# A change to a kernel

A Trainium2 kernel in Tile for eight cores. Each change is traced through the code before it is run; then its result is given, and at the end why.

## The inputs

From the reference program:

~~~python
D_MODEL = 2048
BATCH = 1
SEQ = 256
DEPTH = 1
A_HEADS = 16
A_HEAD_DIM = 128
A_PATTERNS = ((128, 1), (512, 4), (2048, 16))
A_BLOCK = 128
A_WIDTH = A_HEADS * A_HEAD_DIM
B_HEADS = 16
Q_LORA = 512
KV_LORA = 512
QK_NOPE = 128
QK_ROPE = 64
V_HEAD = 128
ROPE_THETA = 10000.0
Q_BLOCK = 128
N_KEYS = 128
N_EXPERTS = N_KEYS * N_KEYS
PEER_HEADS = 8
PEER_QDIM = 256
PEER_TOPK = 16
PEER_CHUNK = 128
LN_EPS = 1e-5
RMS_EPS = 1e-6
ALPHA = (2.0 * DEPTH) ** 0.25
BETA = (8.0 * DEPTH) ** -0.25
NEG = -1e30
IN_SIZES = (A_WIDTH, A_WIDTH, A_WIDTH, Q_LORA, KV_LORA, QK_ROPE, 2 * D_MODEL)
IN_WIDTH = sum(IN_SIZES)
IN_SPLITS = tuple(int(v) for v in np.cumsum(IN_SIZES)[:-1])
kernel_name = 'hybrid_dilated_mla_peer_deepnorm'
~~~

The reference program's inputs, by name, type and shape, before any split over the cores:

~~~text
x: bfloat16 [1, 256, 2048]
w_in: bfloat16 [1, 2048, 11328]
b_gates: bfloat16 [1, 4096]
a_w_out: bfloat16 [1, 2048, 2048]
mla_q_norm: bfloat16 [1, 512]
mla_w_uq: bfloat16 [1, 512, 3072]
mla_kv_norm: bfloat16 [1, 512]
mla_w_ukv: bfloat16 [1, 512, 4096]
mla_w_out: bfloat16 [1, 2048, 2048]
w_out: bfloat16 [1, 2048, 2048]
ln1_g: bfloat16 [1, 2048]
ln1_b: bfloat16 [1, 2048]
peer_w_query: bfloat16 [1, 2048, 2048]
peer_sub_keys_1: bfloat16 [1, 128, 128]
peer_sub_keys_2: bfloat16 [1, 128, 128]
peer_expert_down: bfloat16 [1, 16384, 2048]
peer_expert_up: bfloat16 [1, 16384, 2048]
ln2_g: bfloat16 [1, 2048]
ln2_b: bfloat16 [1, 2048]
~~~

## The kernel

This version passes the check below.

~~~python
import math
import ml_dtypes
import numpy as np
import concourse.bass as bass
import concourse.tile as tile
from concourse import mybir
F32 = mybir.dt.float32
BF = mybir.dt.bfloat16
F16 = mybir.dt.float16
U16 = mybir.dt.uint16
ALU = mybir.AluOpType
AF = mybir.ActivationFunctionType
AX = mybir.AxisListType
GROUPS = [list(range(8))]
ALPHA = 2.0 ** 0.25
KB = 1024
_CORES = ("core_a", "core_b", "hbm")
def input_shard_spec():
    return {
        "a_w_out": (None, None, _CORES),
        "mla_w_uq": (None, None, _CORES),
        "mla_w_ukv": (None, None, _CORES),
        "mla_w_out": (None, None, _CORES),
        "w_out": (None, _CORES, None),
        "peer_w_query": (None, None, _CORES),
        "peer_expert_down": (None, _CORES, None),
        "peer_expert_up": (None, _CORES, None),
    }
def _alibi_tables():
    out = np.zeros((8, 128, 2, 2, 384), dtype=ml_dtypes.bfloat16)
    i = np.arange(256)[:, None]
    j = np.arange(256)[None, :]
    d = i - j
    cnt = ((d >= 0) & (d <= 128)).astype(np.float64)
    cnt += (d >= 0) & (d % 4 == 0)
    cnt += (d >= 0) & (d % 16 == 0)
    for head in range(16):
        slope = 2.0 ** (-8.0 * (head + 1) / 16)
        val = np.where(cnt > 0, -slope * d + np.log(np.maximum(cnt, 0.5)), -1e30)
        hi = val.astype(ml_dtypes.bfloat16)
        lo = np.where(cnt > 0, val - hi.astype(np.float64), 0.0).astype(ml_dtypes.bfloat16)
        for part, m in enumerate((hi, lo)):
            out[head // 2, :, part, head % 2, 0:128] = m[0:128, 0:128]
            out[head // 2, :, part, head % 2, 128:384] = m[128:256, :]
    return out.reshape(8, 128, 1536)
def _rope_table():
    half = 32
    inv = (np.float32(10000.0) ** (-np.arange(half, dtype=np.float32) / half)).astype(np.float32)
    ang = np.arange(256, dtype=np.float32)[:, None] * inv[None, :]
    c = np.cos(ang).T.astype(np.float32)
    s = np.sin(ang).T.astype(np.float32)
    swap = np.zeros((64, 64), np.float32)
    for m in range(64):
        swap[(m + 32) % 64, m] = 1.0
    return np.concatenate(
        [np.concatenate([c, c], 0), np.concatenate([-s, s], 0), swap], 1
    )
def kernel(tc: tile.TileContext, ins: dict, outs: list) -> None:
    nc = tc.nc
    v, sc, te, gp, sy = nc.vector, nc.scalar, nc.tensor, nc.gpsimd, nc.sync
    pid = sy.partition_id()
    pidv = v.partition_id()
    with (
        tc.sbuf_pool(name="arena", bufs=1) as ar,
        tc.sbuf_pool(name="small", bufs=1) as sm,
        tc.sbuf_pool(name="work", bufs=2) as wk,
        tc.psum_pool(name="pmm", bufs=4) as pmm,
        tc.psum_pool(name="plg", bufs=2) as plg,
        tc.psum_pool(name="ptp", bufs=2) as ptp,
    ):
        def at(off, shape, dt, name):
            return ar.tile(shape, dt, name=name, offset=int(off))
        bump = {"p": 36 * KB}
        slots = {}
        def early(shape, dt, name):
            size = int(np.prod(shape[1:])) * mybir.dt.size(dt)
            size = -(-size // 32) * 32
            t = at(bump["p"], shape, dt, name)
            bump["p"] += size
            assert bump["p"] <= 64 * KB, name
            return t
        def early2(shape, dt, name):
            n, offs = slots.setdefault(name, [0, []])
            if n < 2:
                offs.append(bump["p"])
                t = early(shape, dt, f"{name}{n}")
            else:
                t = at(offs[n % 2], shape, dt, f"{name}{n}")
            slots[name][0] += 1
            return t
        def rsqrt(y, x, tmp):
            I32 = mybir.dt.int32
            v.tensor_scalar(tmp.bitcast(I32), x.bitcast(I32), 1, None, op0=ALU.logical_shift_right)
            v.tensor_scalar(y.bitcast(I32), tmp.bitcast(I32), -1.0, 1597463007.0, op0=ALU.mult, op1=ALU.add)
            for _ in range(3):
                v.scalar_tensor_tensor(tmp, y, -0.5, y, op0=ALU.mult, op1=ALU.mult)
                v.tensor_tensor(tmp, tmp, x, op=ALU.mult)
                v.scalar_tensor_tensor(y, tmp, 1.5, y, op0=ALU.add, op1=ALU.mult)
        def mm(name="mm"):
            return pmm.tile([128, 512], F32, name="mm")
        def lg():
            return plg.tile([128, 512], F32, name="lg")
        def xchg(out, in_, **word):
            with tc.collective(replica_groups=GROUPS, shared_outs=[out], sems=1) as cc:
                (s,) = cc.sems
                cc.remote_dma_broadcast_einops(out, in_, remote_sem=s, **word)
                cc.wait_inc(s, 16, acquire=[out])
        class Group:
            def __init__(self, outs):
                self.block = tc.collective(replica_groups=GROUPS, shared_outs=[t[:] for t in outs], sems=len(outs))
                self.cc = self.block.__enter__()
                self.sems = list(self.cc.sems)
            def send(self, out, in_, **word):
                s = self.sems.pop(0)
                self.cc.remote_dma_broadcast_einops(out, in_, remote_sem=s, **word)
                self.cc.wait_inc(s, 16, acquire=[out])
            def close(self):
                self.block.__exit__(None, None, None)
        def load_rows(t, src):
            src = src.rearrange("(k p) c -> p k c", p=128)
            return [lambda k=k: sy.dma_start(out=t[:, k : k + 2], in_=src[:, k : k + 2]) for k in range(0, 16, 2)]
        stack = tc.manual_schedule(
            engines={mybir.EngineType.PE, mybir.EngineType.DVE, mybir.EngineType.Activation, mybir.EngineType.SP}
        )
        stack.__enter__()
        identf = sm.tile([128, 128], F32, name="identf")
        gp.memset(identf[:], 0.0)
        gp.affine_select(
            out=identf[:], in_=identf[:], compare_op=ALU.not_equal, fill=1.0, base=0,
            pattern=[[-1, 128]], channel_multiplier=1,
        )
        identb = sm.tile([128, 128], BF, name="identb")
        identh = sm.tile([128, 128], F16, name="identh")
        onesf = sm.tile([128, 128], F32, name="onesf")
        gp.memset(onesf[:], 1.0 / 2048)
        onesb = sm.tile([128, 2], BF, name="onesb")
        gp.memset(onesb[:], 1.0)
        cmask = sm.tile([128, 128], BF, name="cmask")
        gp.memset(cmask[:], 0.0)
        gp.affine_select(
            out=cmask[:], in_=cmask[:], compare_op=ALU.is_ge, fill=-1e30, base=0,
            pattern=[[-1, 128]], channel_multiplier=1,
        )
        iota16 = sm.tile([128, 16], F16, name="iota16")
        gp.iota(iota16[:], pattern=[[1, 16]], base=0, channel_multiplier=0, allow_small_or_imprecise_dtypes=True)
        xn = at(0, [128, 8, 512], BF, "xn")
        xs = ins["x"][0].rearrange("(c j) (a d) -> a j c d", j=32, a=4)
        for a in range(4):
            (sy if a % 2 == 0 else sc).dma_start(out=xn[32 * a : 32 * a + 32], in_=xs[a])
        w_in = ins["w_in"][0]
        def load_win(t, col, eng=sy):
            src = w_in[:, col].rearrange("(a b j q) c -> a q j b c", a=4, b=8, q=2)
            for a in range(4):
                for q in range(2):
                    eng.dma_start(out=t[32 * a : 32 * a + 32, :, q, :], in_=src[a, q])
        wc = at(96 * KB, [128, 8, 2, 128], BF, "wc")
        load_win(wc[:], bass.ds(pid * 128 + 6144, 128))
        wkr = at(100 * KB, [128, 8, 2, 64], BF, "wkr")
        wqk = [at((102 + 8 * m) * KB, [128, 8, 2, 256], BF, f"wqk{m}") for m in range(2)]
        wv = at(118 * KB, [128, 8, 2, 256], BF, "wv")
        wg = [at((126 + 8 * m) * KB, [128, 8, 2, 256], BF, f"wg{m}") for m in range(2)]
        vrow = sm.tile([4, 128], BF, name="vrow")
        nrow = sm.tile([8, 128], BF, name="nrow")
        gp.dma_start(out=nrow[0:4, :], in_=ins["mla_q_norm"][0].rearrange("(k p) -> k p", k=4))
        gp.dma_start(out=nrow[4:8, :], in_=ins["mla_kv_norm"][0].rearrange("(k p) -> k p", k=4))
        load_win(wkr[:], slice(7168, 7232), gp)
        load_win(wqk[0][:], bass.ds(pid * 256, 256))
        lrow = sm.tile([32, 256], BF, name="lrow")
        for n, nm in enumerate(("ln1_g", "ln1_b", "ln2_g", "ln2_b")):
            sy.dma_start(
                out=lrow[8 * n : 8 * n + 8, :].rearrange("b (a i) -> b a i", a=4),
                in_=ins[nm][0].rearrange("(a b i) -> b a i", a=4, b=8),
            )
        for hf in range(2):
            sy.dma_start(
                out=vrow[2 * hf : 2 + 2 * hf, :],
                in_=ins["b_gates"][0][bass.ds(pid * 256 + 2048 * hf, 256)].rearrange("(m p) -> m p", m=2),
            )
        load_win(wqk[1][:], bass.ds(pid * 256 + 2048, 256))
        load_win(wv[:], bass.ds(pid * 256 + 4096, 256))
        ed = ins["peer_expert_down"][0].rearrange("(e c j) (a d) -> e a j c d", c=4, j=32, a=4)
        EdT, nats = {}, {}
        def load_ed(et):
            nat = at((152, 156, 184, 188, 152, 156, 184, 188, 96, 118, 122, 152, 156, 184, 188, 96)[et] * KB, [128, 4, 512], BF, f"nat{et}")
            for a in range(4):
                sy.dma_start(out=nat[32 * a : 32 * a + 32], in_=ed[et, a])
            nats[et] = nat
        abias = at(149 * KB, [128, 1536], BF, "abias")
        ab_d = nc.inline_tensor(_alibi_tables(), name="c_alibi")
        sy.dma_start(out=abias[:], in_=ab_d[:][bass.ds(pid, 1)].rearrange("o p f -> (o p) f"))
        uq = at(142 * KB, [128, 4, 384], BF, "uq")
        sy.dma_start(out=uq[:], in_=ins["mla_w_uq"][0].rearrange("(k p) c -> p k c", p=128))
        rope_d = nc.inline_tensor(_rope_table(), name="c_rope")
        rope = early([64, 576], F32, "rope")
        sy.dma_start(out=rope[:], in_=rope_d[:])
        ropec, ropes, swp = rope[:, 0:256], rope[:, 256:512], rope[:, 512:576]
        krows = sm.tile([128, 2, 128], BF, name="krows")
        for m in range(2):
            sy.dma_start(out=krows[:, m, :], in_=ins[f"peer_sub_keys_{m + 1}"][0])
        load_ed(0)
        ukv = at(145 * KB, [128, 4, 512], BF, "ukv")
        sy.dma_start(out=ukv[:], in_=ins["mla_w_ukv"][0].rearrange("(k p) c -> p k c", p=128))
        load_win(wg[0][:], bass.ds(pid * 256 + 7232, 256))
        load_ed(1)
        load_win(wg[1][:], bass.ds(pid * 256 + 7232 + 2048, 256))
        awo = at(64 * KB, [128, 16, 256], BF, "awo")
        mwo = at(72 * KB, [128, 16, 256], BF, "mwo")
        wout = at(80 * KB, [128, 2, 2048], BF, "wout")
        wq = at(88 * KB, [128, 8, 2, 256], BF, "wq")
        wq_s = ins["peer_w_query"][0].rearrange("(a b j q) c -> a j b (q c)", a=4, b=8, q=2)
        first = load_rows(awo, ins["a_w_out"][0]) + load_rows(mwo, ins["mla_w_out"][0])
        after = {
            3: [
                lambda k=k, q=q: sy.dma_start(
                    out=wout[:, k, q : q + 512], in_=ins["w_out"][0][128 * k : 128 * k + 128, q : q + 512]
                )
                for q in range(0, 2048, 512)
                for k in range(2)
            ],
            5: [
                lambda a=a, b=b: sy.dma_start(
                    out=wq[32 * a : 32 * a + 32, b : b + 4].rearrange("p b q c -> p b (q c)"), in_=wq_s[a][:, b : b + 4]
                )
                for a in range(4)
                for b in range(0, 8, 4)
            ],
        }
        for f in first:
            f()
        load_ed(2)
        for f in after[3]:
            f()
        load_ed(3)
        chunks = {"n": 0, "limit": 9}
        def blocks(out, lo, src):
            v.transpose(
                out[:].rearrange("p b t q -> p b (t q)").bitcast(F32)[:, :, lo : lo + 32],
                src.bitcast(F32).rearrange("p (b j) -> p b j", j=32),
            )
        def tr_to(n):
            tr(max(0, n - chunks["n"]))
        def tr(n):
            for _ in range(n):
                et, c = divmod(chunks["n"], 4)
                if et >= chunks["limit"]:
                    return
                if c == 0:
                    EdT[et] = at(4 * et * KB, [128, 8, 128, 2], BF, f"EdT{et}")
                blocks(EdT[et], 32 * c, nats[et][:, c, :])
                chunks["n"] += 1
                if c == 3 and et < 4:
                    load_ed(et + 4)
                    for f in after.get(et + 4, ()):
                        f()
                    if et == 3:
                        for n in range(8, 11):
                            load_ed(n)
                elif c == 3 and et < 9:
                    load_ed(et + 7)
        xT = at(160 * KB, [128, 8, 256, 2], BF, "xT")
        for c in range(8):
            blocks(xT, 32 * c, xn[:, c, :])
        v.tensor_copy(identb[:], identf[:])
        vecs = sm.tile([128, 76], F32, name="vecs")
        pst = ptp.tile([128, 1024], BF, name="tp")
        te.transpose(pst[:, 0:8], nrow[:], identb[0:8, 0:8])
        v.tensor_copy(vecs[:, 68:76], pst[:, 0:8])
        gown = sm.tile([128, 1], F32, name="gown")
        v.tensor_copy(gown[:], vecs[:, bass.ds(pidv + 68, 1)])
        bgh = sm.tile([128, 4], F32, name="bgh")
        TILES = [(b, q) for b in range(8) for q in range(2)]
        def proj(out, w, lo, width):
            for n, (b, q) in enumerate(TILES):
                te.matmul(out, w[:, b, q, lo : lo + width], xT[:, b, :, q], start=n == 0, stop=n == 15)
        csend = early([128, 130], F32, "csend")
        ps = mm()
        proj(ps[:, 0:256], wc, 0, 128)
        sc.activation(csend[:, 0:128].bitcast(F16), ps[:, 0:256], AF.Identity, scale=gown[:, 0:1])
        sqc = early([128, 256], BF, "sqc")
        sc.activation(sqc[:], ps[:, 0:256], AF.Square)
        qT = early([128, 2, 256], F16, "qT")
        kT = early([128, 2, 256], F16, "kT")
        vA = early([128, 2, 256], F16, "vA")
        crecv = early([128, 8, 130], F32, "crecv")
        for hh in range(2):
            ps = mm()
            proj(ps[:, 0:256], wqk[0], 128 * hh, 128)
            sc.activation(qT[:, hh, :], ps[:, 0:256], AF.Copy, scale=128.0 ** -0.5)
            if hh == 1:
                ps = lg()
                for t in range(2):
                    te.matmul(
                        ps[:, t : t + 1], sqc[:, 128 * t : 128 * t + 128], onesb[:, 0:1], start=True, stop=True
                    )
                v.tensor_copy(csend[:, 128:130], ps[:, 0:2])
                xchg(crecv[:], csend[:], repeat="R p f -> S p R f")
                v.tensor_copy(identh[:], identf[:])
                sel16f = sm.tile([128, 16], F32, name="sel16f")
                v.tensor_reduce(
                    sel16f[:], identf[:].rearrange("p (r t) -> p t r", t=16), axis=AX.X, op=ALU.add
                )
                sel16 = sm.tile([128, 16], F16, name="sel16")
                v.tensor_copy(sel16[:], sel16f[:])
                tpv = ptp.tile([128, 1024], BF, name="tp")
                te.transpose(tpv[:, 64:68], vrow[:], identb[0:4, 0:4])
                for q in range(2):
                    te.transpose(tpv[:, 32 * q : 32 * q + 32], lrow[:, q::2], identb[0:32, 0:32])
                v.tensor_scalar(bgh[:], tpv[:, 64:68], 0.5, None, op0=ALU.mult)
                v.tensor_copy(
                    vecs[:, 0:64].rearrange("p (n b q) -> p q n b", n=4, q=2),
                    tpv[:, 0:64].rearrange("p (q n b) -> p q n b", q=2, n=4),
                )
                xown = sm.tile([128, 16, 32], F32, name="xown")
                for it in range(2):
                    for q in range(2):
                        v.tensor_scalar(
                            xown[:].rearrange("p (b q) (i t) -> p q i b t", q=2, i=2)[:, q, it],
                            xT[:, :, bass.ds(pidv * 16 + 128 * it, 16), q], ALPHA, None, op0=ALU.mult,
                        )
        for hh in range(2):
            ps = mm()
            proj(ps[:, 0:256], wqk[1], 128 * hh, 128)
            sc.copy(kT[:, hh, :], ps[:, 0:256])
        for t in range(2):
            ps = mm()
            for n, (b, q) in enumerate(TILES):
                te.matmul(
                    ps[:, 0:256], xT[:, b, 128 * t : 128 * t + 128, q], wv[:, b, q, :], start=n == 0, stop=n == 15
                )
            sc.copy(vA[:, t, :], ps[:, 0:256])
        crec = [crecv[:, r, 0:128].bitcast(F16) for r in range(8)]
        ab = abias[:].rearrange("p (s h c) -> p s h c", s=2, h=2)
        asend = [sm.tile([128, 2, 128], F16, name=f"asend{it}") for it in range(2)]
        bsend = [sm.tile([128, 2, 128], F16, name=f"bsend{it}") for it in range(2)]
        qn = early([128, 2, 256], F16, "qn")
        kn = early([128, 2, 256], F16, "kn")
        qr = early([64, 2, 256], F16, "qr")
        krr = early([64, 256], F16, "krr")
        vB = early([128, 2, 256], F16, "vB")
        rms = early([128, 2, 2], F32, "rms")
        rsc = early([128, 2], F32, "rsc")
        units = [(br, hh, it) for it in range(2) for br in "AB" for hh in range(2)]
        state = {}
        def step1(u):
            br, hh, it = units[u]
            L = 128 * (it + 1)
            tk = slice(128 * it, 128 * it + 128)
            ps = lg()
            m = wk.tile([128, 4], F32, name="sm_m")
            if br == "A":
                lo = 0 if it == 0 else 128
                te.matmul(ps[:, 0:L], qT[:, hh, tk], kT[:, hh, 0:L], start=True, stop=False)
                te.matmul(ps[:, 0:L], identb[:], ab[:, 0, hh, lo : lo + L], start=False, stop=False)
                te.matmul(ps[:, 0:L], identb[:], ab[:, 1, hh, lo : lo + L], start=False, stop=True)
                scale = 1.0
            else:
                te.matmul(ps[:, 0:L], qn[:, hh, tk], kn[:, hh, 0:L], start=True, stop=False)
                te.matmul(ps[:, 0:L], qr[:, hh, tk], krr[:, 0:L], start=False, stop=False)
                te.matmul(ps[:, L - 128 : L], identb[:], cmask[:], start=False, stop=True)
                scale = rsc[:, it : it + 1]
            v.reduce_max(m[:, 0:1], ps[:, 0:L], axis=AX.X)
            v.tensor_scalar(m[:, 1:2], m[:, 0:1], scale, -1.0, op0=ALU.mult, op1=ALU.mult)
            e = early2([128, 256], F32, "sm_e")
            sc.activation(e[:, 0:L], ps[:, 0:L], AF.Exp, bias=m[:, 1:2], scale=scale, accum_out=m[:, 2:3])
            state[u] = [m, e]
        def step2(u):
            br, hh, it = units[u]
            L = 128 * (it + 1)
            m, e = state[u]
            v.reciprocal(m[:, 3:4], m[:, 2:3])
            p = early2([128, 256], F16, "sm_p")
            v.tensor_scalar(p[:, 0:L], e[:, 0:L], m[:, 3:4], None, op0=ALU.mult)
            state[u] = p
        def step3(u):
            br, hh, it = units[u]
            L = 128 * (it + 1)
            p = state[u]
            tp = ptp.tile([128, 1024], F16, name="tp")
            for jt in range(it + 1):
                te.transpose(tp[:, 128 * jt : 128 * jt + 128], p[:, 128 * jt : 128 * jt + 128], identh[:])
            pt = early2([128, 256], F16, "sm_pt")
            sc.copy(pt[:, 0:L], tp[:, 0:L])
            state[u] = pt
        def step4(u):
            br, hh, it = units[u]
            pt = state[u]
            vt = vA if br == "A" else vB
            out = (asend if br == "A" else bsend)[it][:, hh, :]
            ps = mm()
            for jt in range(it + 1):
                te.matmul(
                    ps[:, 0:128], vt[:, jt, 128 * hh : 128 * hh + 128], pt[:, 128 * jt : 128 * jt + 128],
                    start=jt == 0, stop=jt == it,
                )
            v.tensor_copy(out, ps[:, 0:128])
        krf = early([64, 256], F32, "krf")
        qrf = early([64, 512], F32, "qrf")
        rt1 = early([64, 512], F32, "rt1")
        rkb = early([128, 256], F32, "rkb")
        def rope_apply(out, src, w, tmp):
            n = w // 256
            ps = mm()
            te.matmul(ps[0:64, 0:w], swp, src, start=True, stop=True)
            def rest():
                v.tensor_tensor(
                    tmp.rearrange("p (n t) -> p n t", n=n), ps[0:64, 0:w].rearrange("p (n t) -> p n t", n=n),
                    ropes.unsqueeze(1).to_broadcast([64, n, 256]), op=ALU.mult,
                )
                v.tensor_tensor(
                    src.rearrange("p (n t) -> p n t", n=n), src.rearrange("p (n t) -> p n t", n=n),
                    ropec.unsqueeze(1).to_broadcast([64, n, 256]), op=ALU.mult,
                )
                v.tensor_tensor(out, src, tmp, op=ALU.add)
            later.append(rest)
        def f_kr():
            ps = mm()
            proj(ps[0:64, 0:256], wkr, 0, 64)
            sc.copy(krf[:], ps[0:64, 0:256])
        diag = early([128, 256], F32, "diag")
        def f_rms():
            ss = early([128, 2, 2], F32, "ss")
            v.tensor_reduce(
                ss[:], crecv[:, :, 128:130].rearrange("p (g r) t -> p g t r", g=2), axis=AX.X, op=ALU.add,
            )
            rmt = early([128, 2, 2], F32, "rmt")
            v.tensor_scalar(ss[:], ss[:], 1.0 / 512, 1e-6, op0=ALU.mult, op1=ALU.add)
            flat = lambda t: t[:].rearrange("p a b -> p (a b)")
            rsqrt(flat(rms), flat(ss), flat(rmt))
            v.tensor_scalar(rsc[:], rms[:, 0, :], 192.0 ** -0.5, None, op0=ALU.mult)
            for t in range(2):
                v.tensor_scalar(
                    diag[:, 128 * t : 128 * t + 128], identf[:], rms[:, 1, t : t + 1], 2048.0,
                    op0=ALU.mult, op1=ALU.mult,
                )
        def f_qr():
            ps = mm()
            for hh in range(2):
                for k in range(4):
                    te.matmul(
                        ps[0:64, 256 * hh : 256 * hh + 256], uq[:, k, 192 * hh + 128 : 192 * hh + 192],
                        crec[k], start=k == 0, stop=k == 3,
                    )
            sc.copy(qrf[:], ps[0:64, :])
        def f_rkb():
            ps = mm()
            te.matmul(ps[:, 0:256], onesf[:], diag[:], start=True, stop=True)
            sc.copy(rkb[:], ps[:, 0:256])
        def f_qn(hh):
            ps = mm()
            for k in range(4):
                te.matmul(ps[:, 0:256], uq[:, k, 192 * hh : 192 * hh + 128], crec[k], start=k == 0, stop=k == 3)
            sc.copy(qn[:, hh, :], ps[:, 0:256])
        def f_kn(hh):
            ps = mm()
            for k in range(4):
                te.matmul(ps[:, 0:256], ukv[:, k, 256 * hh : 256 * hh + 128], crec[4 + k], start=k == 0, stop=k == 3)
            later.append(lambda: v.tensor_tensor(kn[:, hh, :], ps[:, 0:256], rkb[:], op=ALU.mult))
        ukv_v = ukv[:].rearrange("p k (h c) -> p k h c", h=2)
        def f_v(t):
            ps = mm()
            for k in range(4):
                te.matmul(
                    ps[:, 0:256].rearrange("p (h c) -> p h c", h=2), crec[4 + k][:, 128 * t : 128 * t + 128],
                    ukv_v[:, k, :, 128:256], start=k == 0, stop=k == 3,
                )
            sc.activation(vB[:, t, :], ps[:, 0:256], AF.Copy, scale=rms[:, 1, t : t + 1])
        gates = sm.tile([128, 4, 256], F16, name="gates")
        later, now = [], []
        def f_gate(n):
            hf, m = divmod(n, 2)
            ps = mm()
            proj(ps[:, 0:256], wg[hf], 128 * m, 128)
            th = early2([128, 256], F32, "th")
            sc.activation(th[:], ps[:, 0:256], AF.Tanh, bias=bgh[:, n : n + 1], scale=0.5)
            later.append(lambda: v.tensor_scalar(gates[:, n, :], th[:], 0.5, 0.5, op0=ALU.mult, op1=ALU.add))
        def f_rope():
            rope_apply(qr[:].rearrange("p h t -> p (h t)"), qrf[:], 512, rt1[:])
            rope_apply(krr[:], krf[:], 256, rt1[:, 0:256])
        gv = gates[:].rearrange("p (h m) t -> p h m t", h=2)
        tA, yb = {}, {}
        def small(off, shape, dt, name):
            return at(off * KB, shape, dt, name)
        def f_ya(it):
            ps = mm()
            for m in range(2):
                for k in range(16):
                    te.matmul(
                        ps[:, 128 * m : 128 * m + 128], awo[:, k, 128 * m : 128 * m + 128],
                        arecv[it][:, k // 2, k % 2, :], start=k == 0, stop=k == 15,
                    )
            tA[it] = small(128 + it, [128, 2, 128], F32, f"tA{it}")
            v.tensor_tensor(
                tA[it][:], ps[:, 0:256].rearrange("p (m t) -> p m t", m=2), gv[:, 0, :, 128 * it : 128 * it + 128],
                op=ALU.mult,
            )
        def f_yb(it, ms):
            if it not in yb:
                yb[it] = mm()
            for m in ms:
                for k in range(16):
                    te.matmul(
                        yb[it][:, 128 * m : 128 * m + 128], mwo[:, k, 128 * m : 128 * m + 128],
                        brecv[it][:, k // 2, k % 2, :], start=k == 0, stop=k == 15,
                    )
        def f_t(it):
            tk = slice(128 * it, 128 * it + 128)
            tB = small(130 + it, [128, 2, 128], F32, f"tB{it}")
            v.tensor_tensor(tB[:], yb[it][:, 0:256].rearrange("p (m t) -> p m t", m=2), gv[:, 1, :, tk], op=ALU.mult)
            tT = small(132 + 0.5 * it, [128, 2, 128], F16, f"tT{it}")
            v.tensor_tensor(tT[:], tA[it][:], tB[:], op=ALU.add)
            yb[it] = tT
        def f_mix(it):
            tT = yb[it]
            ms = small(144 + 4 * it, [128, 8, 2, 4, 32], F16, f"ms{it}")
            for a in range(4):
                ps = mm()
                for k in range(2):
                    te.matmul(ps[:], tT[:, k, :], wout[:, k, 512 * a : 512 * a + 512], start=k == 0, stop=k == 1)
                src = ps[:].rearrange("p (b j q) -> p b q j", j=32, q=2)
                if a % 2 == 0:
                    sc.copy(ms[:, :, :, a, :], src)
                else:
                    v.tensor_copy(ms[:, :, :, a, :], src)
            group.send(mr[it][:], ms[:].rearrange("p b q a j -> p (b q a j)"), rearrange="R (S t) f -> S (R t) f")
        def flush():
            for f in later:
                f()
            later.clear()
        fill = [
            [f_kr, f_qr, f_rkb, lambda: f_qn(0), lambda: f_qn(1), lambda: f_kn(0), lambda: f_kn(1)],
            [flush, f_rope, lambda: f_v(0), flush], [lambda: f_v(1), lambda: f_gate(0)],
            [lambda: f_gate(1)], [lambda: f_gate(2)], [lambda: f_gate(3)], [lambda: f_ya(0)],
            [lambda: f_yb(0, (0, 1)), lambda: f_t(0)], [lambda: f_mix(0)], [],
        ]
        arecv = [at((168 + 4 * it) * KB, [128, 8, 2, 128], F16, f"arecv{it}") for it in range(2)]
        brecv = [at((176 + 4 * it) * KB, [128, 8, 2, 128], F16, f"brecv{it}") for it in range(2)]
        mr = [at((102 + 4 * it) * KB, [128, 2048], F16, f"mr{it}") for it in range(2)]
        hT = [at((110 + 4 * it) * KB, [128, 8, 16, 16], F16, f"hT{it}") for it in range(2)]
        rrecv = [sm.tile([128, 48], F16, name=f"rrecv{it}") for it in range(2)]
        group = Group([*arecv, *brecv, *mr, *hT, rrecv[0]])
        def send_y(recv, mine):
            group.send(
                recv[:].rearrange("p r h t -> p r (h t)"), mine[:].rearrange("p h t -> p (h t)"),
                repeat="R p f -> S p R f",
            )
        KT = sm.tile([128, 2, 128], BF, name="KT")
        tp = ptp.tile([128, 1024], BF, name="tp")
        for m in range(2):
            te.transpose(tp[:, 128 * m : 128 * m + 128], krows[:, m, :], identb[:])
        v.tensor_copy(KT[:].rearrange("p m k -> p (m k)"), tp[:, 0:256])
        sends = {3: (arecv[0], asend[0]), 5: (brecv[0], bsend[0]), 7: (arecv[1], asend[1]), 9: (brecv[1], bsend[1])}
        f_rms()
        for u in range(10):
            if 1 <= u <= 8:
                step2(u - 1)
            if u < 8:
                step1(u)
            if u != 1:
                now, later[:] = list(later), []
            if u in (3, 5, 7, 8, 9):
                step4(u - 2)
            if u in sends:
                send_y(*sends[u])
            for f in fill[u]:
                f()
            tr((0, 0, 1, 2, 2, 2, 1, 1, 0, 0)[u])
            for f in now:
                f()
            if u in (2, 4, 6):
                step4(u - 2)
            if 1 <= u <= 8:
                step3(u - 1)
            tr((0, 0, 1, 2, 2, 2, 1, 1, 0, 0)[u])
        warm = sm.tile([128, 1], F32, name="warm")
        sc.activation(warm[:], onesf[:, 0:1], AF.Sqrt)
        f_ya(1)
        iot = at(140 * KB, [128, 128, 16], F16, "iot")
        gp.iota(iot[:], pattern=[[1, 128], [0, 16]], base=0, channel_multiplier=0, allow_small_or_imprecise_dtypes=True)
        chunks["limit"] = 16
        tr_to(20)
        def norm_sums(r, r2off, svoff, name):
            r2 = small(r2off, [128, 16, 16], F32, f"r2_{name}")
            sv = small(svoff, [128, 32], F32, f"sv_{name}")
            sc.activation(r2[:], r[:], AF.Square)
            v.tensor_reduce(sv[:, 0:16], r[:].rearrange("p b t -> p t b"), axis=AX.X, op=ALU.add)
            v.tensor_reduce(sv[:, 16:32], r2[:].rearrange("p b t -> p t b"), axis=AX.X, op=ALU.add)
            return r2, sv
        def norm_apply(r, r2, svs, mvoff, n, name, last):
            mv = small(mvoff, [128, 4, 16], F32, f"mv_{name}")
            ps = lg()
            for k, sv in enumerate(svs):
                te.matmul(ps[:, 0:32], onesf[:], sv, start=k == 0, stop=k == len(svs) - 1)
            v.tensor_copy(mv[:, 0, :], ps[:, 0:16])
            v.tensor_tensor(mv[:, 2, :], mv[:, 0, :], mv[:, 0, :], op=ALU.mult)
            v.scalar_tensor_tensor(mv[:, 2, :], ps[:, 16:32], 1e-5, mv[:, 2, :], op0=ALU.add, op1=ALU.subtract)
            sc.activation(mv[:, 3, :], mv[:, 2, :], AF.Sqrt)
            g = vecs[:, 32 * n : 32 * n + 16].unsqueeze(2).to_broadcast([128, 16, 16])
            bvec = vecs[:, 32 * n + 16 : 32 * n + 32].unsqueeze(2).to_broadcast([128, 16, 16])
            v.tensor_tensor(r[:], r[:], mv[:, 0:1, :].to_broadcast([128, 16, 16]), op=ALU.subtract)
            v.tensor_tensor(r2[:], r[:], g, op=ALU.mult)
            v.reciprocal(mv[:, 3, :], mv[:, 3, :])
            v.tensor_tensor(r2[:], r2[:], mv[:, 3:4, :].to_broadcast([128, 16, 16]), op=ALU.mult)
            last(r2, bvec)
        h32 = sm.tile([128, 2, 16, 16], F32, name="h32")
        xown_v = xown[:].rearrange("p b (i t) -> p b i t", i=2)
        ln1 = {}
        def ln1_gather(it):
            ps = lg()
            for b in range(16):
                te.matmul(
                    ps[:, 16 * b : 16 * b + 16], mr[it][:, 128 * b : 128 * b + 128], sel16[:], start=True, stop=True
                )
            rowt = small(133 + it, [128, 16, 16], F32, f"rowt{it}")
            v.tensor_tensor(
                rowt[:], ps[:, 0:256].rearrange("p (b t) -> p b t", b=16), xown_v[:, :, it, :], op=ALU.add,
            )
            ln1[it] = (rowt, *norm_sums(rowt, 135 + it, 137 + it, f"a{it}"))
        def ln1_apply(it):
            rowt, r2, sv = ln1[it]
            hs = small(139 + 0.5 * it, [128, 16, 16], F16, f"hs{it}")
            def ln1_last(tmp, bvec):
                v.tensor_tensor(hs[:], tmp[:], bvec, op=ALU.add)
            norm_apply(rowt, r2, [sv[:]], 137.25 + it, 0, f"a{it}", ln1_last)
            group.send(
                hT[it][:].rearrange("p r b t -> p r (b t)"), hs[:].rearrange("p b t -> p (b t)"),
                repeat="R p f -> S p R f",
            )
        def keep_h(it):
            v.tensor_tensor(
                h32[:, it], ln1[it][1][:], vecs[:, 16:32].unsqueeze(2).to_broadcast([128, 16, 16]), op=ALU.add
            )
        ln1_gather(0)
        ln1_apply(0)
        f_yb(1, (0, 1))
        f_t(1)
        f_mix(1)
        tr_to(30)
        def query(it):
            base = 128 + 6 * it
            qs = small(base, [128, 2, 128], F16, f"qs{it}")
            ps = mm()
            for m in range(2):
                for n, (b, q) in enumerate(TILES):
                    te.matmul(
                        ps[:, 128 * m : 128 * m + 128].rearrange("p (r t) -> p r t", r=8),
                        wq[:, b, q, 128 * m : 128 * m + 128], hT[it][:, :, n, :], start=n == 0, stop=n == 15,
                    )
            sc.copy(qs[:].rearrange("p m t -> p (m t)"), ps[:, 0:256])
            return qs
        def scores(it, qs):
            base = 128 + 6 * it
            ps = lg()
            for m in range(2):
                te.matmul(ps[:, 128 * m : 128 * m + 128], qs[:, m, :], KT[:, m, :], start=True, stop=True)
            S0 = small(base + 1, [128, 2, 128], F32, f"S0{it}")
            sc.copy(S0[:].rearrange("p n k -> p (n k)"), ps[:, 0:256])
            S1 = small(base + 2, [128, 2, 128], F32, f"S1{it}")
            top = sm.tile([128, 2, 16], F32, name=f"top{it}")
            tix = sm.tile([128, 2, 16], U16, name=f"tix{it}")
            for n in range(2):
                v.max(top[:, n, 0:8], S0[:, n, :])
                v.max_index(tix[:, n, 0:8], top[:, n, 0:8], S0[:, n, :])
                v.match_replace(out=S1[:, n, :], in_to_replace=top[:, n, 0:8], in_values=S0[:, n, :], imm_value=-3.0e38)
                v.max(top[:, n, 8:16], S1[:, n, :])
                v.max_index(tix[:, n, 8:16], top[:, n, 8:16], S1[:, n, :])
            tixf = sm.tile([128, 2, 16], F16, name=f"tixf{it}")
            v.tensor_copy(tixf[:], tix[:])
            C0 = small(base + 3, [128, 16, 16], F32, f"C0{it}")
            v.tensor_tensor(
                C0[:], top[:, 0, :].unsqueeze(2).to_broadcast([128, 16, 16]),
                top[:, 1, :].unsqueeze(1).to_broadcast([128, 16, 16]), op=ALU.add,
            )
            C1 = small(base + 4, [128, 256], F32, f"C1{it}")
            ts = sm.tile([128, 16], F32, name=f"ts{it}")
            pos = sm.tile([128, 16], U16, name=f"pos{it}")
            cf = C0[:].rearrange("p a b -> p (a b)")
            v.max(ts[:, 0:8], cf)
            v.max_index(pos[:, 0:8], ts[:, 0:8], cf)
            v.match_replace(out=C1[:], in_to_replace=ts[:, 0:8], in_values=cf, imm_value=-3.0e38)
            v.max(ts[:, 8:16], C1[:])
            v.max_index(pos[:, 8:16], ts[:, 8:16], C1[:])
            return tixf, ts, pos
        def decode(it, tixf, ts, pos):
            base = 128 + 6 * it
            rinfo = sm.tile([128, 3, 16], F16, name=f"rinfo{it}")
            gz = sm.tile([128, 4], F32, name=f"gz{it}")
            ge = sm.tile([128, 16], F32, name=f"ge{it}")
            v.tensor_scalar(gz[:, 0:1], ts[:, 0:1], -1.0, None, op0=ALU.mult)
            sc.activation(ge[:], ts[:], AF.Exp, bias=gz[:, 0:1], accum_out=gz[:, 1:2])
            pu = sm.tile([128, 2, 16], U16, name=f"pu{it}")
            pf = sm.tile([128, 2, 16], F16, name=f"pf{it}")
            v.tensor_scalar(pu[:, 0], pos[:], 4, None, op0=ALU.logical_shift_right)
            v.tensor_scalar(pu[:, 1], pos[:], 15, None, op0=ALU.bitwise_and)
            v.tensor_copy(pf[:], pu[:])
            eq = small(base + 5, [128, 2, 16, 16], F16, f"eq{it}")
            v.tensor_tensor(
                eq[:], pf[:].unsqueeze(3).to_broadcast([128, 2, 16, 16]),
                iota16[:].unsqueeze(1).unsqueeze(1).to_broadcast([128, 2, 16, 16]), op=ALU.is_equal,
            )
            v.tensor_tensor(eq[:], eq[:], tixf[:].unsqueeze(2).to_broadcast([128, 2, 16, 16]), op=ALU.mult)
            with nc.allow_low_precision("one-hot pick of an integer below 128"):
                v.tensor_reduce(rinfo[:, 0:2, :], eq[:], axis=AX.X, op=ALU.add)
            v.reciprocal(gz[:, 2:3], gz[:, 1:2])
            v.tensor_scalar(rinfo[:, 2, :], ge[:], gz[:, 2:3], None, op0=ALU.mult)
            return rinfo
        def route(it, rinfo):
            rsend = sm.tile([16, 8, 48], F16, name=f"rsend{it}")
            tp = ptp.tile([128, 1024], F16, name="tp")
            for q in range(3):
                te.transpose(tp[0:16, 128 * q : 128 * q + 128], rinfo[:, q, :], identh[:])
            v.tensor_copy(
                rsend[:].rearrange("k s (q t) -> k s q t", q=3),
                tp[0:16, 0:384].rearrange("k (q s t) -> k s q t", q=3, s=8),
            )
            (xchg if it else group.send)(rrecv[it][:], rsend[:], rearrange="R p S f -> S (R p) f")
            if it == 0:
                group.close()
            return rrecv[it]
        def onehots(it, rrecv):
            oh2 = small(144, [128, 128, 16], F16, f"oh2{it}")
            oh1 = small(148, [128, 128, 16], F16, f"oh1{it}")
            def rb(q):
                return rrecv[:, 16 * q : 16 * q + 16].unsqueeze(1).to_broadcast([128, 128, 16])
            v.tensor_tensor(oh2[:], rb(1), iot[:], op=ALU.is_equal)
            v.tensor_tensor(oh1[:], rb(0), iot[:], op=ALU.is_equal)
            v.tensor_tensor(oh1[:], oh1[:], rb(2), op=ALU.mult)
            return oh2, oh1
        def gate_matrix(it, oh2, oh1):
            gs = small(176 + 4 * it, [128, 8, 16, 16], F16, f"gs{it}")
            for tg in range(4):
                ps = mm()
                for u in range(4):
                    t = 4 * tg + u
                    te.matmul(ps[:, 128 * u : 128 * u + 128], oh2[:, :, t], oh1[:, :, t], start=True, stop=True)
                src = ps[:].rearrange("p (u s i) -> p s i u", u=4, s=8)
                dst = gs[:, :, :, 4 * tg : 4 * tg + 4]
                if tg % 2 == 0:
                    sc.copy(dst, src)
                else:
                    v.tensor_copy(dst, src)
            G = Gs[it]
            send_G[it](
                G[:].rearrange("p r i t -> p r (i t)"), gs[:].rearrange("p s i t -> p s (i t)"),
                rearrange="R p S f -> S p R f",
            )
            return G
        Gs = [small(184 + 4 * it, [128, 8, 16, 16], F16, f"G{it}") for it in range(2)]
        AT = [small(160 + 4 * it, [128, 16, 8, 16], F16, f"AT{it}") for it in range(2)]
        Eu = {}
        ETS = [*range(8, 14), 14, 15, 1, 2, 0, 3, 4, 5, 6, 7]
        def load_up(lo, hi):
            for et in ETS[lo:hi]:
                off = (96, 100, 104, 118, 122, 152, 156, 0)[et] if et < 8 else 64 + 4 * (et - 8)
                Eu[et] = at(off * KB, [128, 2048], BF, f"Eu{et}")
                for q in range(0, 2048, 1024):
                    sy.dma_start(
                        out=Eu[et][:, q : q + 1024],
                        in_=ins["peer_expert_up"][0][128 * et : 128 * et + 128, q : q + 1024],
                    )
        def down(it, g, after={}):
            ps = mm()
            for et in range(4 * g, 4 * g + 4):
                o = ps[:, 128 * (et % 4) : 128 * (et % 4) + 128].rearrange("p (r t) -> p r t", r=8)
                for n, (b, q) in enumerate(TILES):
                    te.matmul(o, EdT[et][:, b, :, q], hT[it][:, :, n, :], start=n == 0, stop=n == 15)
                after.get(et - 4 * g, lambda: None)()
            sc.activation(AT[it][:, 4 * g : 4 * g + 4].rearrange("p e r t -> p (e r t)"), ps[:], AF.Gelu)
        def weigh(it, G):
            Gv = G[:].rearrange("p r i t -> p i r t")
            for q in range(4):
                d = AT[it][:, 4 * q : 4 * q + 4]
                v.tensor_tensor(d, d, Gv[:, 4 * q : 4 * q + 4], op=ALU.mult)
        def up(it, c, ys, n0):
            ps = mm()
            for et in ETS:
                te.matmul(
                    ps[:].rearrange("p (a f) -> p a f", a=4), AT[it][:, et].rearrange("p r t -> p (r t)"),
                    Eu[et][:].rearrange("p (a c f) -> p c a f", a=4, c=4)[:, c], start=et == ETS[0], stop=et == ETS[-1],
                )
            dst = ys[:, n0 : n0 + 4].rearrange("p (b q) a j -> p q a b j", q=2)
            src = ps[:].rearrange("p (a b j q) -> p q a b j", a=4, b=2, q=2)
            sc.copy(dst[:, 0], src[:, 0])
            v.tensor_copy(dst[:, 1], src[:, 1])
        def send(it, c, n, ys):
            yr = yrs[it, c]
            last.send(yr[:], ys[:].rearrange("p n a j -> p (n a j)"), rearrange="R (S t) f -> S (R t) f")
            return yr
        def gather(it, c, n, yr, rfin, r2, sv):
            ps = lg()
            w = 4 * n
            for b in range(w):
                te.matmul(
                    ps[:, 16 * b : 16 * b + 16], yr[:, 128 * b : 128 * b + 128], sel16[:], start=True, stop=True,
                )
            r = rfin[:, 4 * c : 4 * c + w, :]
            v.scalar_tensor_tensor(
                r, h32[:, it, 4 * c : 4 * c + w, :], ALPHA, ps[:, 0 : 16 * w].rearrange("p (b t) -> p b t", b=w),
                op0=ALU.mult, op1=ALU.add,
            )
            q = r2[:, 4 * c : 4 * c + w, :]
            sc.activation(q, r, AF.Square)
            v.tensor_reduce(sv[:, c, 0:16], r.rearrange("p b t -> p t b"), axis=AX.X, op=ALU.add)
            v.tensor_reduce(sv[:, c, 16:32], q.rearrange("p b t -> p t b"), axis=AX.X, op=ALU.add)
        out_v = outs[0][0].rearrange("(i r t) (a f) -> i a t r f", i=2, r=8, a=8)
        def ln2(it, rfin, r2, svs):
            base = 128 + 4 * it
            oT = small(base + 3, [128, 4, 2, 16, 2], BF, f"oT{it}")
            def last(tmp, bvec):
                for q in range(2):
                    v.tensor_tensor(
                        oT[:].rearrange("p c s t q -> p q s c t")[:, q],
                        tmp[:].rearrange("p (s c q) t -> p q s c t", s=2, q=2)[:, q],
                        bvec.rearrange("p (s c q) t -> p q s c t", s=2, q=2)[:, q], op=ALU.add,
                    )
            norm_apply(rfin, r2, svs, base + 2.5, 1, f"b{it}", last)
            oN = small(base + 3.5, [128, 256], BF, f"oN{it}")
            v.transpose(oN[:].bitcast(F32), oT[:].rearrange("p c s t q -> p (c s t q)").bitcast(F32))
            return oN
        def finish(it, oN):
            orc = orcs[it]
            last.send(orc[:], oN[:], repeat="R p f -> S p R f")
            for a in range(8):
                (sy if it == 0 else (sy, sc, sy, sc, sy, sc, gp, gp)[a]).dma_start(out=out_v[it, a], in_=orc[16 * a : 16 * a + 16])
        send_G = {0: xchg}
        load_up(0, 1)
        qs0 = query(0)
        got = {}
        def second():
            ln1_gather(1)
            tr(4)
        down(0, 0, {0: lambda: got.update(a=scores(0, qs0)), 2: second})
        down(0, 1, {0: lambda: ln1_apply(1)})
        tr_to(42)
        got["i"] = decode(0, *got["a"])
        tr_to(48)
        load_up(1, 6)
        down(0, 2)
        qs1 = query(1)
        load_up(6, 10)
        for it in range(2):
            keep_h(it)
        tr(64)
        load_up(10, 16)
        down(0, 3, {0: lambda: got.update(r=route(0, got["i"])), 1: lambda: got.update(a=scores(1, qs1))})
        oh = onehots(0, got["r"])
        down(1, 0)
        ri1 = decode(1, *got["a"])
        down(1, 1, {3: lambda: got.update(g=gate_matrix(0, *oh))})
        G0 = got["g"]
        down(1, 2, {1: lambda: got.update(r=route(1, ri1))})
        weigh(0, G0)
        oh = onehots(1, got["r"])
        down(1, 3)
        yrs = {
            (i, c): small(off, [128, 512 * n], F16, f"yr{i}{c}")
            for i, c, n, off in ((0, 0, 4, 4), (1, 0, 2, 8), (1, 2, 1, 10), (1, 3, 1, 11))
        }
        orcs = [small(12 + 4 * it, [128, 8, 256], BF, f"orc{it}") for it in range(2)]
        last = Group([Gs[1], yrs[0, 0], yrs[1, 0], yrs[1, 2], orcs[0], yrs[1, 3], orcs[1]])
        send_G[1] = last.send
        sc.activation(warm[:], onesf[:, 0:1], AF.Sqrt)
        ys = small(168, [128, 16, 4, 32], F16, "ys0")
        for c in range(4):
            up(0, c, ys, 4 * c)
            if c == 1:
                G1 = gate_matrix(1, *oh)
            if c == 2:
                weigh(1, G1)
        yr = send(0, 0, 4, ys)
        rf = [small(128 + 4 * it, [128, 16, 16], F32, f"rfin{it}") for it in range(2)]
        r2 = [small(129 + 4 * it, [128, 16, 16], F32, f"r2_b{it}") for it in range(2)]
        sv = [small(130 + 4 * it, [128, 4, 32], F32, f"sv_b{it}") for it in range(2)]
        ysa = small(172, [128, 8, 4, 32], F16, "ys1a")
        up(1, 0, ysa, 0)
        gather(0, 0, 4, yr, rf[0], r2[0], sv[0])
        up(1, 1, ysa, 4)
        yra = send(1, 0, 2, ysa)
        oN = ln2(0, rf[0], r2[0], [sv[0][:, 0]])
        ysb = small(174, [128, 4, 4, 32], F16, "ys1b")
        up(1, 2, ysb, 0)
        yrb = send(1, 2, 1, ysb)
        finish(0, oN)
        gather(1, 0, 2, yra, rf[1], r2[1], sv[1])
        ysc = small(175, [128, 4, 4, 32], F16, "ys1c")
        up(1, 3, ysc, 0)
        yrc = send(1, 3, 1, ysc)
        gather(1, 2, 1, yrb, rf[1], r2[1], sv[1])
        gather(1, 3, 1, yrc, rf[1], r2[1], sv[1])
        oN = ln2(1, rf[1], r2[1], [sv[1][:, c] for c in (0, 2, 3)])
        finish(1, oN)
        last.close()
        stack.__exit__(None, None, None)
~~~

## The check

Each version is built for the chip and then run in the instruction-level simulator with its race detector on. The run must end, and the outputs must be finite and agree with the reference within bounds. A version can fail by a data race, a semaphore race, a deadlock, NaN or inf, wrong values, a read of memory that it has not written, or a refusal by the build. The simulator fills memory that was never written with NaN and refuses most reads of bytes that still belong to an earlier tile. Tile gives a tile its slot at its first write; tiles of one tag take their slots in the order in which the code first writes them, while other ready work may be reordered; a deadlock over slots is found when the kernel is built.

## Change 1, to the kernel above

~~~diff
--- before.py
+++ after.py
@@ -406,7 +406,7 @@
                     tmp.rearrange("p (n t) -> p n t", n=n), ps[0:64, 0:w].rearrange("p (n t) -> p n t", n=n),
                     ropes.unsqueeze(1).to_broadcast([64, n, 256]), op=ALU.mult,
                 )
-                v.tensor_tensor(
+                gp.tensor_tensor(
                     src.rearrange("p (n t) -> p n t", n=n), src.rearrange("p (n t) -> p n t", n=n),
                     ropec.unsqueeze(1).to_broadcast([64, n, 256]), op=ALU.mult,
                 )
@@ -517,7 +517,7 @@
                 for k in range(2):
                     te.matmul(ps[:], tT[:, k, :], wout[:, k, 512 * a : 512 * a + 512], start=k == 0, stop=k == 1)
                 src = ps[:].rearrange("p (b j q) -> p b q j", j=32, q=2)
-                if a % 2 == 0:
+                if it == 1 or a % 2 == 0:
                     sc.copy(ms[:, :, :, a, :], src)
                 else:
                     v.tensor_copy(ms[:, :, :, a, :], src)
@@ -526,9 +526,15 @@
             for f in later:
                 f()
             later.clear()
+        KT = sm.tile([128, 2, 128], BF, name="KT")
+        def f_keys():
+            tp = ptp.tile([128, 1024], BF, name="tp")
+            for m in range(2):
+                te.transpose(tp[:, 128 * m : 128 * m + 128], krows[:, m, :], identb[:])
+            v.tensor_copy(KT[:].rearrange("p m k -> p (m k)"), tp[:, 0:256])
         fill = [
             [f_kr, f_qr, f_rkb, lambda: f_qn(0), lambda: f_qn(1), lambda: f_kn(0), lambda: f_kn(1)],
-            [flush, f_rope, lambda: f_v(0), flush], [lambda: f_v(1), lambda: f_gate(0)],
+            [flush, f_rope, flush, lambda: f_v(0), lambda: f_gate(0)], [lambda: f_v(1), f_keys],
             [lambda: f_gate(1)], [lambda: f_gate(2)], [lambda: f_gate(3)], [lambda: f_ya(0)],
             [lambda: f_yb(0, (0, 1)), lambda: f_t(0)], [lambda: f_mix(0)], [],
         ]
@@ -543,11 +549,6 @@
                 recv[:].rearrange("p r h t -> p r (h t)"), mine[:].rearrange("p h t -> p (h t)"),
                 repeat="R p f -> S p R f",
             )
-        KT = sm.tile([128, 2, 128], BF, name="KT")
-        tp = ptp.tile([128, 1024], BF, name="tp")
-        for m in range(2):
-            te.transpose(tp[:, 128 * m : 128 * m + 128], krows[:, m, :], identb[:])
-        v.tensor_copy(KT[:].rearrange("p m k -> p (m k)"), tp[:, 0:256])
         sends = {3: (arecv[0], asend[0]), 5: (brecv[0], bsend[0]), 7: (arecv[1], asend[1]), 9: (brecv[1], bsend[1])}
         f_rms()
         for u in range(10):
@@ -577,7 +578,7 @@
         iot = at(140 * KB, [128, 128, 16], F16, "iot")
         gp.iota(iot[:], pattern=[[1, 128], [0, 16]], base=0, channel_multiplier=0, allow_small_or_imprecise_dtypes=True)
         chunks["limit"] = 16
-        tr_to(20)
+        tr_to(24)
         def norm_sums(r, r2off, svoff, name):
             r2 = small(r2off, [128, 16, 16], F32, f"r2_{name}")
             sv = small(svoff, [128, 32], F32, f"sv_{name}")
@@ -630,11 +631,12 @@
                 h32[:, it], ln1[it][1][:], vecs[:, 16:32].unsqueeze(2).to_broadcast([128, 16, 16]), op=ALU.add
             )
         ln1_gather(0)
+        tr_to(26)
         ln1_apply(0)
         f_yb(1, (0, 1))
         f_t(1)
         f_mix(1)
-        tr_to(30)
+        tr_to(36)
         def query(it):
             base = 128 + 6 * it
             qs = small(base, [128, 2, 128], F16, f"qs{it}")
@@ -827,23 +829,23 @@
         got = {}
         def second():
             ln1_gather(1)
-            tr(4)
-        down(0, 0, {0: lambda: got.update(a=scores(0, qs0)), 2: second})
-        down(0, 1, {0: lambda: ln1_apply(1)})
-        tr_to(42)
-        got["i"] = decode(0, *got["a"])
-        tr_to(48)
+            tr(2)
+        down(0, 0, {1: second, 3: lambda: ln1_apply(1)})
+        tr(64)
+        down(0, 1)
         load_up(1, 6)
         down(0, 2)
         qs1 = query(1)
-        load_up(6, 10)
+        load_up(6, 16)
         for it in range(2):
             keep_h(it)
-        tr(64)
-        load_up(10, 16)
-        down(0, 3, {0: lambda: got.update(r=route(0, got["i"])), 1: lambda: got.update(a=scores(1, qs1))})
+        def both():
+            got.update(a=scores(0, qs0))
+            got.update(i=decode(0, *got["a"]))
+        down(0, 3, {1: both})
+        got.update(a=scores(1, qs1))
+        down(1, 0, {2: lambda: got.update(r=route(0, got["i"]))})
         oh = onehots(0, got["r"])
-        down(1, 0)
         ri1 = decode(1, *got["a"])
         down(1, 1, {3: lambda: got.update(g=gate_matrix(0, *oh))})
         G0 = got["g"]
~~~

### Trace

1. Hunks in order.
 - `rope_apply`: the multiply of `src` by `ropec` moves from `v` to `gp`. `src` is `qrf` or `krf`, SBUF fp32.
 - `f_mix`: for `it == 1` all four PSUM copies go to `sc`.
 - `KT` and its transposes become `f_keys`, run in `fill[2]`; tag `tp` of `ptp`.
 - `fill[1]` becomes flush, `f_rope`, flush, `f_v(0)`, `f_gate(0)`; `fill[2]` becomes `f_v(1)`, `f_keys`.
 - The `tr` targets become 24, 26 and 36, then `tr(2)` in `second`, then `tr(64)` before `down(0, 1)`.
 - `second` and `ln1_apply(1)` both sit in `down(0, 0)`.
 - `load_up(6, 16)` is one call.
 - `scores(0)` and `decode(0)` sit in `down(0, 3)`, `scores(1)` follows it, and `route(0)` sits in `down(1, 0)` at index 2.

2. The GpSimd multiply. Is it legal? The operands are `src` (`qrf` or `krf`, filled by `sc.copy` from PSUM) and `ropec = rope[:, 0:256]`, all in SBUF. The Trainium skill's PSUM page bars GpSimd from PSUM only; the operand in `ps` stays in the `v.tensor_tensor` above. All operands are fp32 at partition 0. Legal.

3. Is it ordered? Before it, the PE reads `src` in `te.matmul(ps[0:64, 0:w], swp, src, ...)`; after it, `v.tensor_tensor(out, src, tmp, op=ALU.add)` reads the result. Both pairs cross engines on tracked tiles, so Tile emits the waits. The two GpSimd multiplies touch different tiles, `qrf` and `krf`, and only read `rope`. `rt1` is used by DVE alone: mult, add, mult, add. GpSimd is outside the manual engine set, so it may be reordered, but only among ready work. Could a Pool instruction ahead of it wait on something behind it? The first group send needs `asend[0]`, complete at `step4(1)` in u=3, whose DVE copy is issued after the rope adds. That send therefore depends on the multiply and cannot precede it in a dependency order. No cycle.

4. The `later` list by hand. u=0: `now` is empty; the fill appends kn0 and kn1. u=1: the swap is skipped; flush runs kn0 and kn1; `f_rope` appends two rests; flush runs both; `f_gate(0)` appends gate0. u=2: `now` = [gate0], run after the fill. `step1(2)` is the first B unit and reads `qn`, `kn`, `qr`, `krr`; all were issued in u=0 and u=1. `f_v(0)` precedes `step4(2)` in u=4; `f_v(1)` in u=2 precedes the it=1 units. Gate1 runs in u=4, gate2 in u=5, gate3 in u=6. `f_ya(0)` in u=6 reads gates 0 and 1; `f_t(0)` in u=7 reads 2 and 3. Every reader follows its writer.

5. Slots here. In u=1 `pmm` takes two rope tiles, one for `f_v(0)` and one for `f_gate(0)`: four, each with an early reader. The `th` slots alternate; `f_gate(2)` in u=4 reuses slot 0 after gate0 read it in u=2. `early` receives the same names and sizes in a different order, so its end address is unchanged.

6. `f_keys`. `krows` is loaded and `identb` written long before. Its `tp` follows step3(0)'s and precedes step3(1)'s in the two-slot ring; the DVE copy that frees it follows at once. `KT` is first read in `scores(0)`. All names exist when the lambdas run.

7. `f_mix(1)`: `sc.copy(ms[:, :, :, a, :], src)` has the same form for odd `a` as for even, PSUM fp32 into SBUF fp16. Legal.

8. `tr` counts. The loop does 18 chunks; then 24, 26, 36, 38, and 64 at the limit of 16 tiles. Chunk 19 finishes et 4 and loads nat11 at 152 KB, after nat4 there was consumed. Chunk 23 loads nat12 at 156, 27 nat13 at 184, 31 nat14 at 188, 35 nat15 at 96, whose prior tile nat8 has just been consumed. Thus all naturals are requested before `tr(64)`. EdT9 at 36 KB starts at chunk 36, in `second`, on dead `early` tiles. `down(0, 0)` needs EdT0 to EdT3 (16 chunks); `down(0, 1)` to `down(0, 3)` follow all 64.

9. LN1 of it=1. `mr[1]` was sent by `f_mix(1)` before. `second` after et 1 makes `rowt1`; `ln1_apply(1)` after et 3 uses it and sends `hT[1]`, still the eighth send of nine. `query(1)` comes later. `plg` tiles are each evacuated promptly.

10. Arena overlaps of the moved routing, in KiB. qs0 128, S0 129, S1 130, C0 131, C1 132, eq0 133; rowt0 at 133 is dead after `ln1_apply(0)`. qs1 at 134 is written over rowt1 (134), dead after `ln1_apply(1)`. Does `scores(1)` at 135 and 136 destroy the `r2` tiles that `keep_h` reads? `keep_h(it)` is issued before `down(0, 3)`, and `scores(1)` after it. Closed by that order and the tile release.

11. `load_up(6, 16)`. Eu14 and Eu15 cover `wq` after `query(1)`; Eu1 and Eu2 cover `mr`, gathered; Eu0, Eu3 to Eu6 cover nats 15, 9 to 12, consumed by `tr(64)`. Eu7 at 0 KB covers EdT[0], which `down(1, 0)` still reads later in the code. Is that a deadlock or stale read? The slot goes to Eu7 only after every accessor of EdT[0], so the SP load waits for et 0 of `down(1, 0)`. What does that matmul need? PE: `down(0, 3)`, `scores(0)`, `scores(1)`; ACT: the S0 copies, the exp and the Gelus; DVE: `tr(64)`, `keep_h`, the top-k; and `hT[1]`, sent earlier. None lies behind Eu7 on SP. The moved `route(0)` comes after et 2, so its send, on whichever queue, is not needed by et 0. No cycle.

12. Engine order around `route(0)`. DVE: top-k(0), decode(0), top-k(1), the `rsend` copy, `onehots(0)`. PE: `scores(1)`, et 0 to 2, then the transposes waiting on `rinfo0`, which DVE reaches without them. ACT: S0(0), exp, Gelu(0,3), S0(1), Gelu(1,0). These are acyclic. `pmm` needs at most the open `down` tile with earlier ones draining.

13. Collectives. `route(0)` pops the last of nine semaphores and closes the group; the separate exchanges of G0 and `rrecv[1]` come later, in `down(1, 1)` and `down(1, 2)`. `got["a"]` holds scores(0) for `decode(0)` inside `both`, then scores(1) for `decode(1)`; `got["r"]` is set before `onehots(0)`. Which queue issues the remote sends is not printed; nothing above turns on it.

14. Forecast. No fault was found. The riskiest access is the Eu7 load over EdT[0] ahead of `down(1, 0)`; it is closed by the release after et 0, which precedes `lambda: got.update(r=route(0, got["i"]))` at index 2. Next is the Pool multiply, closed by tracked dependencies on `src`. The version should pass.

Verdict before the run: it passes the check (chance of passing: 87 in 100).

### Result

The version passed the check.

## Why change 1 passed

A near version deadlocked:

~~~text
concourse.bass_interp.DeadlockException: Deadlock detected!
Tile S01_1674 (needed by I-1675, InstTensorCopy from kernel.py::658) is waiting for a slot of tag 'offset=138240 bytes=1024 bufs=1 align_bytes=32' of pool 'arena' (bufs=1); all of that tag's slots are held by r2_a0_1059.
If the tiles on a line above must be live at the same time, raise bufs= for their tag or give some of them another tag.
If tiles on the same bytes must be live at the same time, give one of them other bytes, for example with offset= or a larger ring window.
Core 0, ins I-1679, InstMax from kernel.py::663 deadlocked waiting for instruction I-1675, InstTensorCopy from kernel.py::658 to complete in instruction I-1679
[cut]
~~~

From that version to this one:

~~~diff
--- before.py
+++ after.py
@@ -838,4 +838,6 @@
         qs1 = query(1)
         load_up(6, 16)
+        for it in range(2):
+            keep_h(it)
         def both():
             got.update(a=scores(0, qs0))
@@ -844,6 +846,4 @@
         got.update(a=scores(1, qs1))
         down(1, 0, {2: lambda: got.update(r=route(0, got["i"]))})
-        for it in range(2):
-            keep_h(it)
         oh = onehots(0, got["r"])
         ri1 = decode(1, *got["a"])
~~~

The near version broke at the arena bytes at 135 KiB. `norm_sums` puts `r2_a0` there (`135 + it`, it=0), and `scores(1)` puts `S01` there (`base + 1`, base = 134). 135 × 1024 = 138240, the offset in the near version's message. `keep_h(0)` is the last reader of `r2_a0`, through `ln1[it][1]`. 136 KiB holds the same kind of pair: `r2_a1`, then `S11`.

In this version `for it in range(2): keep_h(it)` is issued before `both` and before `got.update(a=scores(1, qs1))`. DVE therefore reads both r2 tiles first, their slots are freed, and `S01` can be written.

The near version issued `keep_h` after `down(1, 0, ...)`, behind the `v.max` calls of `scores(1)` on DVE, whose order is fixed by `manual_schedule`. The message shows `S01_1674` waiting for a slot held by `r2_a0_1059`, and InstMax waiting for the copy into `S01`. `keep_h(0)`, which would free the slot, stood behind that InstMax. That it is the missing release is read from the code; the printed part of the message names the holder but not the access that would free it.

The deciding rule comes from the message and the code: a tile on the same bytes gets them only after the earlier tile's last access, so that access must not sit behind the new tile's reader on the same engine where `manual_schedule` fixes that engine's order. The passing kernel before the change also kept `keep_h` ahead of `scores(1)`.

On a chip. No chip run of this version is shown, and a pass in the simulator leaves that open.

The trace in hindsight. Step 10 decided it: it put `scores(1)` at 135 and 136 on the `r2` tiles and closed the doubt by the issue of `keep_h` before it, which is exactly what the near version lacked. Step 14 named the Eu7 load over EdT[0] as the riskiest access; the near run's deadlock arose instead at step 10's pair. The pass settles, for the simulator, the open doubts on the Eu7 wait (step 11), the GpSimd multiply (step 3) and the engine order around `route(0)` (step 12). The queue of the remote sends is not printed; step 13 says so and rests nothing on it.

To carry over. When a change moves work that writes a tile at a fixed arena offset, find the last reader of the tile already on those bytes and check that, on its engine, it is issued before anything that waits for the new tile.
